# A change to a kernel

A Trainium2 kernel in raw Bass for eight cores. Each change is traced through the code before it is run; then its result is given, and at the end why.

## The inputs

From the reference program:

~~~python
D_MODEL = 1024
BATCH = 8
SEQ = 4096
DEPTH = 2
N_MIXERS = 2
D_FF = 2816
D_PLE = 256
CONV_WIDTH = 3
RET_HEADS = 4
RET_QK_DIM = D_MODEL // RET_HEADS
RET_V_DIM = 2 * RET_QK_DIM
RET_CHUNK = 128
ROPE_BASE = 10000.0
NORM_EPS = 1e-6
N_CONV_LAYERS = (DEPTH + N_MIXERS - 1) // N_MIXERS
N_RET_LAYERS = DEPTH // N_MIXERS
N_NORMS = 8
FFN1_PRE, FFN1_POST, MIX_PRE, MIX_POST, FFN2_PRE, FFN2_POST, PLE_PRE, PLE_POST = range(N_NORMS)
kernel_name = "hybrid_shortconv_retention_macaron"
def setup_inputs(seed: int = 0) -> dict:
    key = jax.random.key(seed)
    ks = jax.random.split(key, 16)
    f32 = jnp.float32
    def w(k, shape, fan_in):
        return jax.random.normal(k, shape, f32) * (fan_in ** -0.5)
    ret_in_width = 2 * RET_HEADS * RET_QK_DIM + 2 * RET_HEADS * RET_V_DIM
    return {
        "x": jax.random.normal(ks[0], (BATCH, SEQ, D_MODEL), f32),
        "p": jax.random.normal(ks[1], (DEPTH, BATCH, SEQ, D_PLE), f32),
        "norm_g": 1.0 + 0.05 * jax.random.normal(ks[2], (DEPTH, N_NORMS, D_MODEL), f32),
        "ffn1_w_gate": w(ks[3], (DEPTH, D_MODEL, D_FF), D_MODEL),
        "ffn1_w_up": w(ks[4], (DEPTH, D_MODEL, D_FF), D_MODEL),
        "ffn1_w_down": w(ks[5], (DEPTH, D_FF, D_MODEL), D_FF),
        "ffn2_w_gate": w(ks[6], (DEPTH, D_MODEL, D_FF), D_MODEL),
        "ffn2_w_up": w(ks[7], (DEPTH, D_MODEL, D_FF), D_MODEL),
        "ffn2_w_down": w(ks[8], (DEPTH, D_FF, D_MODEL), D_FF),
        "conv_w_in": w(ks[9], (N_CONV_LAYERS, D_MODEL, 3 * D_MODEL), D_MODEL),
        "conv_w": w(ks[10], (N_CONV_LAYERS, CONV_WIDTH, D_MODEL), CONV_WIDTH),
        "conv_w_out": w(ks[11], (N_CONV_LAYERS, D_MODEL, D_MODEL), D_MODEL),
        "ret_w_in": w(ks[12], (N_RET_LAYERS, D_MODEL, ret_in_width), D_MODEL),
        "ret_w_out": w(ks[13], (N_RET_LAYERS, RET_HEADS * RET_V_DIM, D_MODEL), RET_HEADS * RET_V_DIM),
        "ple_w_proj": w(ks[14], (DEPTH, D_PLE, D_MODEL), D_PLE),
        "ple_w_gate": w(ks[15], (DEPTH, D_MODEL, D_MODEL), D_MODEL),
    }
~~~

## The kernel

This version passes the check below. Parts that the changes do not touch are left out, as marked.

~~~python
import numpy as np
import concourse.bass as bass
import concourse.mybir as mybir
from concourse.bass_utils import run_bass_kernel_spmd
F32 = mybir.dt.float32
BF16 = mybir.dt.bfloat16
AF = mybir.ActivationFunctionType
ALU = mybir.AluOpType
P = 128
D = 1024
KC = D // P
DFF = 2816
FC = DFF // P
DPLE = 256
TT = 512
NB = TT // P
# ... lines 17 to 21 left out
N_CORES = 8
SEQ = 4096
NT = SEQ // TT
NBLK = SEQ // P
# ... lines 26 to 28 left out
SUBS = [("ffn", 0, 1, FFN1_POST, (0, MIX_PRE)), ("conv", 0, 0, MIX_POST, (0, FFN2_PRE)),
        ("ffn", 0, 2, FFN2_POST, (0, PLE_PRE)), ("ple", 0, 0, PLE_POST, (1, FFN1_PRE)),
        ("ffn", 1, 1, FFN1_POST, (1, MIX_PRE)), ("ret", 1, 0, MIX_POST, (1, FFN2_PRE)),
# ... lines 32 to 41 stand in the diff
    return [("pg", l, k) for k in range(KC)] + [("pp", l, k) for k in range(2)]
# ... lines 43 to 53 left out
SETF = FC // 2
SET = 7
STAGE = 2
SCRA = 7
# ... lines 58 to 64 stand in the diff
    plan = []
    def w(stage, units):
        assert len(units) % 2 == 0
        plan.extend(("w", tuple(units[i:i + 2]), stage) for i in range(0, len(units), 2))
# ... lines 69 to 78 stand in the diff
    def ple(l, stage):
        room(("px", l, 0), stage, 8)
# ... lines 81 to 104 left out
        self.unit = {}
# ... lines 106 to 138 left out
def hid_buffer(p):
    return p % 3 if p < NPAIR - 2 else 0 if p == NPAIR - 2 else 2
def hid_before(p):
    return max(n for n in range(p) if hid_buffer(n) == hid_buffer(p))
def schedule(ring):
    steps = []
    stage = [0]
    pace = [0, 0]
# ... lines 147 to 150 left out
    def stage_to(n):
        while staged[0] < min(n, len(names)):
            add("ls", staged[0])
            staged[0] += 1
    def stage_next():
        n = staged[0]
        if n < len(names) and n < staged[1] + STAGE and n > 0 and names[n][1] == names[n - 1][1]:
            stage_to(n + 1)
    normed = [0] * (LAST + 2)
    def add(*s):
        steps.append(s)
        if s[0] == "tail":
            normed[s[1] + 1] += 1
    def pump(most, held=None, ahead=False):
        while ring.next < len(ring.entries) and most > 0:
            ent = ring.entries[ring.next]
            if ent["stage"] > stage[0] + (1 if ahead else 0):
                return
            if any(o["left"] for o in ent["before"]):
                return
            if ent["name"][0] == "px" and ent["name"][2] < NT - 3 and normed[sub_of("ple", ent["name"][1], 0)] < NB * (ent["name"][2] + 1):
                return
            most -= 1
            ent["on"] = True
            ring.next += 1
            if ent["kind"] == "w":
                add("w", ent["id"], held or holder[0])
            elif ent["kind"] == "q":
                stage_to(ent["src"] + 1)
                add("q", ent["id"])
                staged[1] += 1
            elif ent["name"][0] == "p":
                add("p", *ent["name"][1:])
            elif ent["name"][0] == "px" and ent["name"][2] < NT - 3:
                add("px", ent["name"][1], ent["name"][2])
            elif ent["name"][0] == "hid":
                add("hl", ent["name"][1], ent["name"][2])
    def need_unit(u):
        ent = ring.unit[u][0] if u in ring.unit else ring.set[u] if u in ring.set else ring.room[u]
        while not ent["on"]:
            n = ring.next
            pump(1, None, True)
            assert ring.next > n, u
    def done(u):
        ent = ring.unit[u][0] if u in ring.unit else ring.set[u] if u in ring.set else ring.room[u]
        ent["left"] -= 1
# ... lines 197 to 199 left out
        pace[0] = 0 if t == 0 else 1 if t == NT - 1 else 3
    def tick(loads=True):
        stage_next()
        if not loads:
            pace[1] -= 1
        else:
            pump(2 if pace[0] else 1)
        pace[1] += 1
        if loads and pace[0] and pace[1] % pace[0] == 0:
            pump(2 if pace[0] == 1 else 1, None, True)
        for q in pend:
            q[0] -= 1
        due = [q for q in pend if q[0] <= 0]
        pend[:] = [q for q in pend if q[0] > 0]
        for q in due:
            add(*q[1])
# ... lines 216 to 228 stand in the diff
            for f in range(SETF):
                need_unit(("g", i, a, f))
# ... lines 231 to 241 stand in the diff
                    if f == 1:
# ... lines 243 to 249 stand in the diff
                    pump(1, None, True)
                elif k == 0 or f % 2 == 0:
                    pump(1)
            if s == NQ - 1:
# ... lines 254 to 306 stand in the diff
            need_unit(("hid", i, j))
        add("hl", i, 2)
        for part in range(3):
# ... lines 310 to 491 left out
        stage[0] = 9
# ... lines 493 to 525 left out
    add("xl", "pre", 0, 0)
# ... lines 527 to 541 stand in the diff
        stage[0] = STAGE_OF[i]
        pace[0] = 0
        after = SUBS[i + 1][0] if not last else None
# ... lines 545 to 559 left out
def xn_buffer(i, tag):
    kind = SUBS[i][0]
    if kind == "ffn":
        return (tag + SHIFT[i]) % 4
    if tag == 0 and kind != "ple":
        return 4
    if kind == "conv":
        return tag % 2
# ... lines 568 to 581 stand in the diff
        self.parts, self.quad = {}, {}
        self.hidden, self.hload = {}, {}
        self.rg, self.ro = Tally(), Tally()
        self.xb, self.xl_before, self.xout = {}, {}, {}
        self.xn = {}
        self.pair, self.freed = {}, []
        xbs, xouts, xns = [], [0] * 4, [0] * 5
        hids, hls = [0] * 4, [0] * 3
        def take(key, *frees):
            n = len(self.freed)
            self.pair[key] = n
            self.freed.append(frees)
        def store(i, bi):
            s = self.xb["res", i, bi][0]
            xouts[s] += 16
# ... lines 597 to 617 stand in the diff
                if s[3] == 0:
                    self.ts.mark(s[1:3])
            elif k == "q":
                name = ring.entries[s[1]]["name"]
                before = list(self.parts.values())[-1] if self.parts else (0, 0, 0)
# ... lines 623 to 631 stand in the diff
            elif k == "dq":
                self.dq.mark(s[1:])
# ... lines 634 to 691 left out
            elif k == "ro":
                take(s, ("xsum", len(self.post) + 1))
                self.ro.mark(s[1:])
# ... lines 695 to 709 stand in the diff
            return ("cow", self.cow[1, u[1]]) if u[1] < KC - 1 else ("co", self.co[1, NT - 1, NB - 1])
# ... lines 711 to 723 left out
    def set_left(self, name):
        if name[0] == "g":
            return [("gm", 7 * self.gq[name[1], name[2], NQ - 1, name[3]])]
        _, i, j = name
        return [("dqw", self.dqw[i, j])] if j < SETF - 1 else [("dm", 7 * self.dq[i, NPAIR - 1])]
# ... lines 729 to 737 stand in the diff
        return self.set_left(o["name"]) if o["kind"] == "q" else self.room_left(o["name"])
# ... lines 739 to 750 left out
def sub_of(kind, l, w):
    return next(i for i, s in enumerate(SUBS) if s[0] == kind and s[1] == l and s[2] == w)
def build(T=SEQ):
# ... lines 754 to 757 left out
    C = Counts(steps, ring)
    ENT = ring.entries
    SETS = list(ring.set)
    def din(name, shape):
        return nc.dram_tensor(name, list(shape), F32, kind="ExternalInput").ap()
# ... lines 763 to 775 left out
    xn_d = nc.dram_tensor("xn", [T, D], BF16, kind="Internal").ap()
    hid_d = nc.dram_tensor("hid", [NT, 2, P, FC, 2 * P], BF16, kind="Internal").ap()
# ... lines 778 to 782 left out
    def sbuf(name, shape, dt):
        return enter(nc.sbuf_tensor(name, [P] + list(shape), dt))
    xb = sbuf("xb", [4, D], F32)
    xo = sbuf("xo", [2, D], BF16)
    gr = sbuf("gr", [3, D], F32)
    junky = sbuf("junky", [D], BF16)
    junkx = sbuf("junkx", [D], BF16)
    stat = sbuf("stat", [32], F32)
    negh = sbuf("negh", [1], F32)
    ident = sbuf("ident", [P], BF16)
# ... lines 793 to 797 left out
    gtmp = sbuf("gtmp", [6, TT], F32)
# ... lines 799 to 801 left out
    psum = enter(nc.psum_tensor("ps", [P, 8, 512], F32))
    psum16 = psum.bitcast(BF16)
    def view(ap, shape):
        if len(shape) == 2:
            return ap.rearrange("p (a b) -> p a b", a=shape[0])
        if len(shape) == 3:
            return ap.rearrange("p (a b c) -> p a b c", a=shape[0], b=shape[1])
        return ap
# ... lines 810 to 819 left out
    def room_b16(name, off, *shape):
        n = int(np.prod(shape))
        at = ring.room[name]["slot"] * CELL + off // 2
        return view(wring[:, at:at + n], shape)
    def unit(u):
# ... lines 825 to 841 stand in the diff
        return {1: tbuf[2], 2: x0[:, 0:4], 3: x1[:, 0:4], 4: tbuf[0], 5: x1[:, 4:8],
# ... lines 843 to 852 left out
    stage = [view(stg[:, j], (2, 2, TT)) for j in range(STAGE)]
# ... lines 854 to 874 left out
    on = [gtmp[:, 2 + 2 * j:4 + 2 * j].rearrange("p a b -> p (a b)").bitcast(BF16).rearrange("p (n e) -> p n e", n=NB) for j in range(2)]
# ... lines 876 to 885 left out
    BS, BO, BP, BD = 0, 1, 3, 6
# ... lines 887 to 892 left out
    def pair_of(key):
        return 2 * (C.pair[key] % 4)
    def both(b):
# ... lines 896 to 908 stand in the diff
    s_w = [enter(nc.semaphore("s_w%d" % j)) for j in range(NLOAD)]
    s_stg = [enter(nc.semaphore("s_stg%d" % j)) for j in range(STAGE)]
    s_hst = [enter(nc.semaphore("s_hst%d" % j)) for j in range(4)]
    s_hld = [enter(nc.semaphore("s_hld%d" % j)) for j in range(3)]
    s_xin = [enter(nc.semaphore("s_xin%d" % j)) for j in range(4)]
    s_xout = [enter(nc.semaphore("s_xout%d" % j)) for j in range(4)]
    s_xno = [enter(nc.semaphore("s_xno%d" % j)) for j in range(2)]
    s_xni = [enter(nc.semaphore("s_xni%d" % j)) for j in range(5)]
# ... lines 917 to 919 left out
    s_ktm = [enter(nc.semaphore("s_ktm%d" % j)) for j in range(2)]
# ... lines 921 to 936 stand in the diff
        for o in ent["before"]:
            for name, n in C.left(o):
                eng.wait_ge(S[name], n)
    def tables_free(eng, j):
        for bi in range(NBLK - 4 + 2 * j, NBLK - 2 + 2 * j):
# ... lines 942 to 948 left out
    def tensor(pe):
        def landed(u):
            ent = ring.unit[u][0]
            pe.wait_ge(s_w[ent["sem"]], ent["landed"])
# ... lines 953 to 977 stand in the diff
            k = NQ * a + s
            b0, b1 = pair_of(("gq", *key, 0)), pair_of(("gq", *key, 1))
            x = moving(i, k)
            w = weight_set("g", *key[:2], f)
            ts = 5 * (C.ts[i, k] - 1)
# ... lines 983 to 989 stand in the diff
            products = ((5, W5, b0 + 1, True, 0), (4, W4, b1, True, 3), (1, W1, b0, True, 4), (6, W6, b1 + 1, True, 1),
                        (3, W3, b0 + 1, False, 2), (2, W2, b1, False, 0), (7, W7, b0, False, 5))
            for n, (operand, wk, bank, begin, summed_at) in enumerate(products):
# ... lines 993 to 998 left out
                for c in range(4):
                    ins = pe.matmul(psum[:, bank], w[:, wk, c * P:(c + 1) * P], x[operand][:, c], start=begin and c == 0, stop=c == 3,
                                    skip_group_check=True)
                ins.then_inc(S["gm"], 1)
        def down(i, p):
            q = C.dq[i, p]
            b0, b1 = pair_of(("dq", i, p, 0)), pair_of(("dq", i, p, 1))
# ... lines 1006 to 1101 left out
        pj = [0]
# ... lines 1103 to 1201 left out
        def gates(t, c):
# ... lines 1203 to 1210 left out
            wt = unit(("rg", c))
            for k in range(KC):
                ins = pe.matmul(psum[:, bb + c % 2], wt[:, k * P:(k + 1) * P], xn[0][:, k], start=k == 0, stop=k == KC - 1)
            ins.then_inc(S["rg"], 1)
        def ret_out(i, t, n):
            b = pair_of(("ro", i, t, n))
            banks_free(("ro", i, t, n))
            for c in range(4 * H):
# ... lines 1219 to 1222 left out
                wt = unit(("ro", c))
                for hf in range(2):
                    ins = pe.matmul(psum[:, b + hf], yr[c // 8][:, c % 8, n * P:(n + 1) * P], wt[:, hf * 512:(hf + 1) * 512],
                                    start=c == 0, stop=c == 4 * H - 1)
                if c == 4 * H - 1:
                    ins.then_inc(S["ro"], 1)
                elif t == NT - 1 and n == NB - 1:
# ... lines 1230 to 1251 stand in the diff
                down(*s[1:])
            elif k == "ci":
# ... lines 1254 to 1271 left out
    def scalar(act):
        def pre_squares(r, slot):
            if r > 1:
                act.wait_ge(S["xsq"], r - 1)
            act.activation(junkx[:], xb[:, slot], AF.Square, scale=1.0 / 32.0,
                           accum_out=stat[:, 12 + r % 4:13 + r % 4]).then_inc(S["xsq"], 1)
        def down_squares(i, bi):
            q = C.post[i, bi]
            act.wait_ge(S["fix"], 4 * C.dq[i, bi // 2] - (0 if bi % 2 else 2))
            if q > 1:
                act.wait_ge(S["ysq"], q - 1)
            else:
                act.wait_ge(S["warm"], 1)
            act.activation(junky[:], both(pair_of(("dq", i, bi // 2, bi % 2))), AF.Square, scale=2.0 / 32.0,
# ... lines 1286 to 1293 stand in the diff
                act.wait_ge(S["oso%d" % (hd % 2)], 16 * (hd // 2))
            act.wait_ge(S["or"], c + 1)
            act.activation(on[hd % 2][:, n], psum[:, BO + n % 2], AF.Copy,
                           scale=stat[:, 28 + c % 2:29 + c % 2]).then_inc(S["on"], 1)
# ... lines 1298 to 1303 left out
        def half(c, j):
# ... lines 1305 to 1308 left out
            else:
                g = 2 * n + j
                u = 8 * NT * H + g
                act.wait_ge(S["pj"], u + 1)
                act.wait_ge(S["k0"], 2 * NT * H)
# ... lines 1314 to 1328 stand in the diff
            if k == "first":
                n = s[1]
# ... lines 1331 to 1361 stand in the diff
                if q > 2:
                    act.wait_ge(S["hq"], 2 * (q - 2))
                act.wait_ge(S["gm"], 7 * (q - 1) + 1)
                act.activation(m5[q % 2], psum[:, b0 + 1], AF.Copy).then_inc(S["gc"], 1)
                act.wait_ge(S["gm"], 7 * (q - 1) + 2)
                act.activation(m4[q % 2], psum[:, b1], AF.Copy).then_inc(S["gc"], 1)
# ... lines 1368 to 1371 left out
                before = s[1:]
# ... lines 1373 to 1376 left out
            elif k == "q":
# ... lines 1378 to 1382 left out
                for at, src in ((W4, w[:, 1, 1]), (W3, w[:, 0, 0])) if name[0] == "g" else ((W5, w[:, 1, 1]), (W2, w[:, 0, 0])):
# ... lines 1384 to 1393 stand in the diff
                q = C.dq[i, p]
# ... lines 1395 to 1404 stand in the diff
                        act.wait_ge(S["fix"], 4 * (q - 2))
                    act.wait_ge(S["dm"], 7 * (q - 1) + 1)
                    act.activation(m5[p % 2], psum[:, b0 + 1], AF.Copy).then_inc(S["dmc"], 1)
                elif part == 1:
                    act.wait_ge(S["dm"], 7 * (q - 1) + 2)
                    act.activation(m4[p % 2], psum[:, b1], AF.Copy).then_inc(S["dmc"], 1)
# ... lines 1411 to 1486 left out
            elif k == "rg":
# ... lines 1488 to 1494 left out
                act.activation(sgb[n % 4], psum[:, pair_of(("rg", t, c - c % 2)) + c % 2], AF.Silu).then_inc(S["gs"], 1)
    def vector(dve):
# ... lines 1497 to 1504 stand in the diff
            dve.scalar_tensor_tensor(out=xo[:, (r - 1) % 2], in0=xb[:, slot], scalar=stat[:, 20 + r % 4:21 + r % 4],
                                     in1=gr[:, gs], op0=ALU.mult, op1=ALU.mult).then_inc(S["xo"], 1)
        def post(i, bi, y):
            q = C.post[i, bi]
            slot, landed = C.xb["res", i, bi]
            gs, gn = gain_slot(1 + 2 * i)
# ... lines 1511 to 1516 left out
            dve.tensor_tensor(out=xb[:, slot], in0=y, in1=xb[:, slot], op=ALU.add).then_inc(S["xsum"], 1)
        def turn_first(hd, g, j):
# ... lines 1519 to 1522 left out
            cs = cst[t % 2]
# ... lines 1524 to 1553 left out
        def gated_early(g):
# ... lines 1555 to 1557 left out
            dve.tensor_tensor(out=yr[0][:, g], in0=sga[g % 3], in1=ot[:, g], op=ALU.mult).then_inc(S["gy"], 1)
        rot2 = [None]
        dve.memset(negh[:], -0.5).then_inc(S["init"], 1)
# ... lines 1561 to 1581 stand in the diff
                tags = [xn_buffer(i, 2 * n), xn_buffer(i, 2 * n + 1)]
# ... lines 1583 to 1592 stand in the diff
                        b, c = C.xout[o[1], o[2]]
                        dve.wait_ge(s_xout[b], c)
                    else:
                        dve.wait_ge(S["gm"], 7 * C.gq[i, (n - 2) // NQ, (n - 2) % NQ, SETF - 1])
# ... lines 1597 to 1610 left out
            elif k == "gq":
                i, a, t, f = s[1:]
                q = C.gq[s[1:]]
                b0, b1 = pair_of((*s, 0)), pair_of((*s, 1))
                r5, r1 = m5[q % 2], m1[q % 2]
                gm, gf, gl = 7 * (q - 1), 4 * (q - 1), 2 * (q - 1)
# ... lines 1617 to 1621 left out
                dve.tensor_tensor(out=r1, in0=r1, in1=psum[:, b1], op=ALU.subtract).then_inc(S["gf"], 1)
                dve.wait_ge(S["gf"], gf + 2)
                dve.tensor_tensor(out=r1, in0=psum[:, b1 + 1], in1=r1, op=ALU.add).then_inc(S["gf"], 1)
                dve.wait_ge(S["gm"], gm + 7)
# ... lines 1626 to 1632 stand in the diff
                elif first < 4:
                    for bi in (NBLK - 2, NBLK - 1):
                        j, c = xn_stored(i, bi)
                        dve.wait_ge(s_xno[j], c)
                else:
# ... lines 1638 to 1647 stand in the diff
                name = ent["name"]
# ... lines 1649 to 1658 left out
            elif k == "sum":
                i, p, part = s[1:]
# ... lines 1661 to 1715 left out
                dve.tensor_copy(out=u[:, 0:2], in_=halo[:, m]).then_inc(S["ch0"], 1)
                dve.wait_ge(S["ci2"], c)
                dve.wait_ge(S["cc"], c)
                dve.tensor_tensor(out=u[:, 2:TT + 2], in0=tmp, in1=psum[:, b + 1], op=ALU.mult).then_inc(S["cu"], 1)
                dve.wait_ge(S["cu"], c)
                dve.tensor_copy(out=halo[:, m], in_=u[:, TT:TT + 2]).then_inc(S["ch"], 1)
# ... lines 1722 to 1729 left out
                dve.tensor_tensor(out=bvt[:, m], in0=tmp, in1=psum[:, bb], op=ALU.mult).then_inc(S["bv"], 1)
# ... lines 1731 to 1799 left out
    def gpsimd(pool):
# ... lines 1801 to 1807 left out
        def post(i, bi):
            q = C.post[i, bi]
            eps = 4.0 * EPS if SUBS[i][0] == "ffn" else EPS
            rsqrt(q % 4, 4 + q % 4, 8 + q % 4, eps, "ysq", q, None, "ya", "yr")
        def pre(i, bi):
# ... lines 1813 to 1824 stand in the diff
                    pool.wait_ge(S[name], n)
# ... lines 1826 to 1910 left out
    def sync(sp):
# ... lines 1912 to 1917 stand in the diff
                    sp.wait_ge(S["yn"], C.post[(o - 1) // 2, NBLK - 1])
                else:
                    sp.wait_ge(S["xo"], max(C.pre[o // 2, b] for b in range(NBLK)))
            sp.dma_start(out=gr[:, gs], in_=ng_d[l, n]).then_inc(s_gr[gs], 16)
        def load_x(kind, i, bi):
            slot, _ = C.xb[kind, i, bi]
            o = C.xl_before[kind, i, bi]
            if o is not None:
                if o[0] == "pre":
                    sp.wait_ge(S["xo"], C.pre[0, o[2]])
                else:
                    os_, on_ = C.xout[o[1], o[2]]
# ... lines 1930 to 1936 stand in the diff
                sp.wait_ge(s_xout[fs], fn)
# ... lines 1938 to 1940 left out
            sp.dma_start(out=xb[:, slot], in_=blk(x_d if i == 0 else xs_d, bi)).then_inc(s_xin[slot], 16)
# ... lines 1942 to 1948 left out
        def load_xn(i, tag):
            kind = SUBS[i][0]
            b, _ = C.xn[i, tag]
            t = tag
# ... lines 1953 to 1963 stand in the diff
                    elif tag < 3:
                        sp.wait_ge(S["ci0"], C.ci[i - 1, NT - 3 + tag, KC - 1])
                    else:
                        sp.wait_ge(S["co"], C.co[i - 1, NT - 1, NB - 1])
# ... lines 1968 to 2009 left out
        def load_hidden(i, p):
# ... lines 2011 to 2019 stand in the diff
            hidden_stored(sp, i, p // 2)
            sp.dma_start(out=hid[i, hid_buffer(p)], in_=hid_d[p // 2, p % 2]).then_inc(s_hld[hid_buffer(p)], 16)
        def store_x(i, bi):
            slot, _ = C.xb["res", i, bi]
            sp.wait_ge(S["xsum"], C.post[i, bi])
            sp.dma_start(out=blk(y_d if i == LAST else xs_d, bi), in_=xb[:, slot]).then_inc(s_xout[slot], 16)
        def store_xn(i, bi):
            s, n = xn_stored(i, bi)
            sp.wait_ge(S["xo"], C.pre[i, bi])
            sp.dma_start(out=blk(xn_d, bi), in_=xo[:, s]).then_inc(s_xno[s], 16)
# ... lines 2030 to 2034 left out
        def turn_k(hd):
# ... lines 2036 to 2038 left out
            if hd >= 2:
                sp.wait_ge(S["bd"], 4 * hd - 4)
# ... lines 2041 to 2043 left out
        for s in steps:
# ... lines 2045 to 2052 stand in the diff
                load_xn(*s[1:])
            elif k == "px":
# ... lines 2055 to 2057 left out
            elif k == "small":
                sp.dma_start(out=cw[:], in_=cw_d).then_inc(S["small"], 16)
# ... lines 2060 to 2067 stand in the diff
                    store_xn(s[1] + 1, s[2])
            elif k == "pe":
# ... lines 2070 to 2105 left out
        for slot in range(4):
# ... lines 2107 to 2113 left out
    for cm in reversed(cms):
        cm.__exit__(None, None, None)
    return nc
def make_consts(T):
# ... lines 2118 to 2132 left out
    cs = np.stack([np.cos(ang), np.sin(ang), -np.sin(ang)], axis=1).astype(f32)
    return {"c_ident": np.eye(P, dtype=f32), "c_mask": mask.reshape(P, H * P), "c_dk": dk, "c_eq": eq, "c_cs": cs}
def pack_weights(w):
    out = []
    def cols(m, c0, n):
# ... lines 2138 to 2146 stand in the diff
            return w["conv_w_out"][0][u[1] * P:(u[1] + 1) * P]
# ... lines 2148 to 2168 left out
    def cols(m, c0, n):
        return m[:, c0:c0 + n].reshape(-1, P, n).transpose(1, 0, 2).reshape(P, -1)
# ... lines 2171 to 2202 left out
    res = run_bass_kernel_spmd(nc, in_maps_of(inputs, SEQ, N_CORES), core_ids=list(range(N_CORES)), trace=False)
    out = np.stack([np.asarray(r["y"]) for r in res.results], axis=0)
    return out.astype(np.float32)
~~~

## The check

Each version is built for the chip and then run in the instruction-level simulator with its race detector on. The run must end, and the outputs must be finite and agree with the reference within bounds. A version can fail by a data race, a semaphore race, a deadlock, NaN or inf, wrong values, a read of memory that it has not written, or a refusal by the build. The simulator fills memory that was never written with NaN and refuses most reads of bytes that still belong to an earlier tile.

## Change 1, to the kernel above

~~~diff
--- before.py
+++ after.py
@@ -32,10 +32,7 @@
         ("ffn", 1, 2, FFN2_POST, (1, PLE_PRE)), ("ple", 1, 0, PLE_POST, None)]
 LAST = len(SUBS) - 1
 STAGE_OF = (0, 2, 3, 5, 6, 8, 10, 12)
-FIRST_LAG = 13
 SHIFT = {0: 0, 2: 3, 4: 0, 6: 3}
-def ffn_units(l, w):
-    return [("gu", w, l, f, g) for f in range(FC) for g in (0, 1)]
 def conv_units():
     return [("ci", m, j) for m in range(KC) for j in (1, 2, 0)] + [("co", m) for m in range(KC)]
 def ple_units(l):
@@ -58,7 +55,6 @@
 SCRB = 4
 NPX = 5
 NPAIR = NBLK // 2
-QUADS = (2, 4, 6)
 NQ = NT // 2
 ON_POOL = {"g": 3, "d": 2}
 def weight_plan():
@@ -69,10 +65,7 @@
     def room(name, stage, cells):
         plan.append(("s", name, stage, cells))
     def ffn(i, l, k, stage):
-        if i in QUADS:
-            plan.extend(("q", ("g", i, a, f), stage) for a in (0, 1) for f in range(SETF))
-        else:
-            w(stage, ffn_units(l, k))
+        plan.extend(("q", ("g", i, a, f), stage) for a in (0, 1) for f in range(SETF))
         room(("hid", i, 1), stage + 1, FC // 2)
         room(("hid", i, 0), stage + 1, FC // 2)
         plan.extend(("q", ("d", i, j), stage + 1) for j in range(SETF))
@@ -216,13 +209,6 @@
     def flush():
         while pend:
             tick(False)
-    def gate_up(i, l, w, t, f):
-        for g in (0, 1):
-            need_unit(("gu", w, l, f, g))
-        add("gu", i, t, f)
-        if t == NT - 1:
-            for g in (0, 1):
-                done(("gu", w, l, f, g))
     def quads(i):
         for k in range(2 * NQ):
             a, s = divmod(k, NQ)
@@ -231,11 +217,20 @@
                 add("gq", i, a, s, f)
                 if s == NQ - 1 and f > 0:
                     done(("g", i, a, f - 1))
+                n = SETF * k + f
+                if i == 0 and n < NBLK - 2 * NB:
+                    if 2 * NB + 2 + n < NBLK:
+                        add("xl", "pre", 0, 2 * NB + 2 + n)
+                    add("pre", 2 * NB + n)
                 if k < 2 * NQ - 1:
-                    if f in (1, 3):
-                        add("xn", i, 2 * (k + 1) + (f == 3))
-                    if f >= SETF - 4 and f != SETF - 3:
-                        add("ts", i, k + 1, max(f - SETF + 3, 0))
+                    first = i == 0 and k == 0
+                    early, late = (4, 8) if first else (1, 6 if i == 0 else 3)
+                    if f in (early, late):
+                        add("xn", i, 2 * (k + 1) + (f == late))
+                    if f == (SETF - 2 if first else SETF - 4):
+                        add("ts", i, k + 1, 0)
+                    if f >= SETF - 2:
+                        add("ts", i, k + 1, f - SETF + 3)
                 else:
                     if 1 <= f < 4:
                         add("xl", "res", i, f - 1)
@@ -243,7 +238,7 @@
                         need_unit(("hid", i, 0))
                     if 5 <= f < 8:
                         add("sum", i, 0, f - 5)
-                if k == 1 and f == 4:
+                if i > 0 and k == 1 and f == 4:
                     add("gain", 2 + 2 * i)
                 tick(False)
                 if k == 2 * NQ - 1:
@@ -254,53 +249,13 @@
                 done(("g", i, a, SETF - 1))
         add("xl", "res", i, 3)
     def first_sums(i, part):
-        if i in QUADS:
+        if SUBS[i][0] == "ffn":
             add("ts", i, 0, part)
     def ffn(i, l, w, nxt, after):
-        if i in QUADS:
-            quads(i)
-        for s in range(0 if i in QUADS else NT // 2):
-            t = 2 * s
-            lag = FIRST_LAG if i == 0 and s == 0 else 0
-            pace[0] = 0 if s == 0 else 1 if s == NT // 2 - 1 else 3
-            for f in range(FC + lag):
-                if f < FC:
-                    gate_up(i, l, w, t, f)
-                if i == 0 and s == 0:
-                    if 2 <= f < 6:
-                        add("hold", f)
-                        add("xl", "pre", 0, NB + f - 2)
-                    if 7 <= f < 11:
-                        add("pre", NB + f - 7)
-                    if 8 <= f < 12:
-                        add("turn", f - 8)
-                    if f == 14:
-                        add("hold", f)
-                    if 18 <= f < 26:
-                        add("pre", 2 * NB + f - 18)
-                    if 14 <= f < 22:
-                        add("xl", "pre", 0, 2 * NB + f - 14)
-                    if f == 14:
-                        add("gain", 1)
-                        add("gain", 2)
-                    if f in (25, 30):
-                        add("xn", 0, 2 if f == 25 else 3)
-                elif i == 0 and t + 2 < NT:
-                    if 4 <= f < 12:
-                        add("pre", (t + 2) * NB + f - 4)
-                    if f < 8:
-                        add("xl", "pre", 0, (t + 2) * NB + f)
-                    if f in (12, 16):
-                        add("xn", 0, t + 2 + (f == 16))
-                if f >= lag:
-                    gate_up(i, l, w, t + 1, f - lag)
-                if t + 2 == NT and 13 <= f < 21 and f % 2 == 1:
-                    add("xl", "res", i, (f - 13) // 2)
-                if t + 2 == NT and f == FC - 4:
-                    need_unit(("hid", i, 0))
-                    for part in range(3):
-                        add("sum", i, 0, part)
-                tick()
+        quads(i)
+        if i == 0:
+            add("gain", 1)
+            add("gain", 2)
         for j in range(SETF):
             need_unit(("d", i, j))
         for j in range(2):
@@ -527,15 +482,20 @@
     add("gain", 0)
     for n in range(1, NB):
         add("xl", "pre", 0, n)
-    for n in range(NB):
+    for n in range(2 * NB):
+        if n == 1:
+            stage_to(1)
+        if n == 3:
+            stage_to(2)
         add("first", n)
-        if n == 0:
-            pump(1, "lead")
-        if n == 2:
-            pump(1, "held")
-        if n == 3:
-            pump(8, "held")
-    add("fcopy", NB - 1)
+        if n + NB < 2 * NB + 2:
+            add("xl", "pre", 0, n + NB)
+        if n in (4, 6):
+            need_unit(("g", 0, 0, n // 2 - 2))
+            stage_next()
+    add("fcopy", 2 * NB - 1)
+    for part in range(3):
+        add("ts", 0, 0, part)
     add("small",)
     for i, (kind, l, w, npost, pre) in enumerate(SUBS):
         last = pre is None
@@ -568,14 +528,12 @@
     if kind == "ple":
         return 2 if tag == NT - 2 else 3
     return tag % 2 if tag < NT else 0
-def hidden_buffer(t, f):
-    return t % 2 * 2 + f // 2 % 2
 class Tally(dict):
     def mark(self, key):
         self[key] = len(self) + 1
 class Counts:
     def __init__(self, steps, ring):
-        self.gu, self.dq, self.ci, self.co, self.pm = Tally(), Tally(), Tally(), Tally(), Tally()
+        self.dq, self.ci, self.co, self.pm = Tally(), Tally(), Tally(), Tally()
         self.post, self.pre = Tally(), Tally()
         self.dqw, self.cow, self.pmw, self.row = Tally(), Tally(), Tally(), Tally()
         self.sums, self.sets, self.gq, self.ts = Tally(), Tally(), Tally(), Tally()
@@ -597,21 +555,15 @@
             self.xout[i, bi] = (s, xouts[s])
         for s in steps:
             k = s[0]
-            if k == "gu":
-                self.gu.mark(s[1:])
-                take(s, ("hh", len(self.gu)))
-                if s[3] % 2:
-                    b = hidden_buffer(*s[2:])
-                    hids[b] += 16
-                    self.hidden[s[1], s[2], s[3] // 2] = (b, hids[b])
-            elif k == "turn":
-                take(s, ("fx", NB + s[1] + 1))
+            if k == "hl":
+                hls[hid_buffer(s[2])] += 16
+                self.hload[s[1:]] = hls[hid_buffer(s[2])]
             elif k == "gq":
                 self.gq.mark(s[1:])
                 q = len(self.gq)
                 take((*s, 0), ("hq", 2 * q - 1))
                 take((*s, 1), ("hq", 2 * q))
-                b = (q - 1) % 4
+                b = (q - 1) % (3 if s[1] == 0 else 4)
                 hids[b] += 16
                 self.quad[s[1:]] = (b, hids[b])
             elif k == "ts":
@@ -623,9 +575,6 @@
                 self.sets.mark(name)
                 n = ON_POOL[name[0]]
                 self.parts[name] = (before[0] + n, before[1] + 5 - n, before[2] + 2)
-            elif k == "hl":
-                hls[hid_buffer(s[2])] += 16
-                self.hload[s[1:]] = hls[hid_buffer(s[2])]
             elif k == "sum":
                 if s[3] == 0:
                     self.sums.mark(s[1:3])
@@ -695,15 +644,12 @@
                 if s[2] == NT - 1 and s[3] == NB - 1:
                     for c in range(4 * H - 1):
                         self.row.mark(c)
-        self.first_freed = [(("fx", n + 1),) for n in range(4)]
+        self.first_freed = [(("fx", NB + n + 1),) for n in range(4)]
     def before(self, key):
         n = self.pair[key]
         return self.freed[n - 4] if n >= 4 else self.first_freed[n]
     def unit_left(self, u):
         k = u[0]
-        if k == "gu":
-            i = sub_of("ffn", u[2], u[1])
-            return "up", self.gu[i, NT - 1, u[3]]
         if k == "ci":
             return "ci0", self.ci[1, NT - 1, u[1]]
         if k == "co":
@@ -729,9 +675,7 @@
     def set_formed(self, name):
         return list(zip(("qw", "qd", "qa"), self.parts[name]))
     def rows_read(self, i, k):
-        if i in QUADS:
-            return "gm", 7 * self.gq[i, k // NQ, k % NQ, SETF - 1]
-        return "up", self.gu[i, 2 * (k - NQ) + 1, FC - 1]
+        return "gm", 7 * self.gq[i, k // NQ, k % NQ, SETF - 1]
     def left(self, o):
         if o["kind"] == "w":
             return [self.unit_left(u) for u in o["name"]]
@@ -825,17 +769,21 @@
         at = ring.unit[u][1]
         return wring[:, at:at + UNIT]
     xn = [scr_b16(8192 * j, KC, TT) for j in range(4)] + [view(stg[:, 0].bitcast(BF16), (KC, TT))]
-    sg = [gtmp[:, j] for j in range(2)]
-    hs = [gtmp[:, 2 + j].bitcast(BF16).rearrange("p (h f t) -> p h f t", h=2, f=2) for j in range(4)]
     m5 = [gtmp[:, j] for j in range(2)]
     m4 = [gtmp[:, 2 + j] for j in range(2)]
     m1 = [gtmp[:, 4 + j] for j in range(2)]
     hid = {(i, j): room_b16(("hid", i, j), 0, FC, 2 * P) for i in (0, 2, 4, 6) for j in range(2)}
     for i in (0, 2, 4, 6):
         hid[i, 2] = view(tb[:, 0:FC * 2 * P], (FC, 2 * P))
-    hsq = [view(ap, (2, 2, 2 * P)) for ap in (junky[:], junkx[:], xo[:, 0], xo[:, 1])]
+    hsq = {(0, 0): junky[:], (0, 1): gr[:, 2, 0:512].bitcast(BF16), (0, 2): gr[:, 2, 512:1024].bitcast(BF16)}
+    for i in (2, 4, 6):
+        for j, ap in enumerate((junky[:], junkx[:], xo[:, 0], xo[:, 1])):
+            hsq[i, j] = ap
+    hsq = {key: view(ap, (2, 2, 2 * P)) for key, ap in hsq.items()}
     tbuf = [view(tb[:, 4 * TT * j:4 * TT * (j + 1)], (4, TT)) for j in range(3)]
     def spare(i):
+        if i == 0:
+            return view(gr[:, 1].bitcast(BF16), (4, TT))
         return view(xb[:, C.xb["res", i, 3][0]].bitcast(BF16), (4, TT))
     def moving(i, k):
         x0, x1 = xn[xn_buffer(i, 2 * k)], xn[xn_buffer(i, 2 * k + 1)]
@@ -896,13 +844,13 @@
         return psum[:, b:b + 2].rearrange("p a b -> p (a b)")
     S = {}
     for name in (
-            "tr", "gate", "up", "dm", "ci1", "ci0", "ci2", "co", "pgm", "pm", "pj", "sk", "bd", "in", "rg", "ro",
+            "tr", "dm", "ci1", "ci0", "ci2", "co", "pgm", "pm", "pj", "sk", "bd", "in", "rg", "ro",
             "dqw", "cow", "pmw", "row",
             "qw", "qd", "qa", "sv", "hsum", "fix", "dmc",
             "gm", "gc", "gv", "gf", "gl", "hq", "tsum",
-            "warm", "ysq", "xsq", "fx", "sg", "cc", "cm", "sgm", "v", "on", "osq", "sb", "gs",
+            "warm", "ysq", "xsq", "fx", "cc", "cm", "sgm", "v", "on", "osq", "sb", "gs",
             "ya", "yr", "xa", "xr", "oa", "or",
-            "init", "yn", "xsum", "xo", "hh", "ch0", "cu", "ch", "c1", "c2", "bv", "e",
+            "init", "yn", "xsum", "xo", "ch0", "cu", "ch", "c1", "c2", "bv", "e",
             "st", "sup", "rb0", "rc", "rb1", "rbk", "k1", "k0", "gy",
             "id", "small", "mask", "ot", "oso0", "oso1"):
         S[name] = enter(nc.semaphore("s_" + name))
@@ -921,16 +869,11 @@
     s_cs = [enter(nc.semaphore("s_cs%d" % j)) for j in range(2)]
     def xn_stored(i, bi):
         n = C.pre[i, bi] - 1
-        return n % 2, 16 * ((n - 2 * NB) // 2 + 1)
+        return n % 2, 16 * (n // 2 + 1)
     def hidden_stored(eng, i, t):
-        if i in QUADS:
-            for f in range(SETF - 4, SETF):
-                b, n = C.quad[i, 1, t // 2, f]
-                eng.wait_ge(s_hst[b], n)
-        else:
-            for f in (SETF - 2, SETF - 1):
-                b, n = C.hidden[i, t, f]
-                eng.wait_ge(s_hst[b], n)
+        for f in range(SETF - 4, SETF):
+            b, n = C.quad[i, 1, t // 2, f]
+            eng.wait_ge(s_hst[b], n)
     def staged(eng, n):
         eng.wait_ge(s_stg[n % STAGE], 16 * (n // STAGE + 1))
     def set_free(eng, ent):
@@ -953,25 +896,6 @@
         def banks_free(key):
             for name, n in C.before(key):
                 pe.wait_ge(S[name], n)
-        def gate_up(i, t, f):
-            _, l, w, _, _ = SUBS[i]
-            b = pair_of(("gu", i, t, f))
-            xt = xn[xn_buffer(i, t)]
-            if f == 0 and (i, t) == (0, 1):
-                pe.wait_ge(S["fx"], 2 * NB)
-            elif f == 0 and (i, t) != (0, 0):
-                s, n = C.xn[i, t]
-                pe.wait_ge(s_xni[s], n)
-            if f == 0 and (i, t) == (0, 0):
-                pe.wait_ge(S["fx"], NB)
-            banks_free(("gu", i, t, f))
-            for g in (0, 1):
-                if t == 0:
-                    landed(("gu", w, l, f, g))
-                wt = unit(("gu", w, l, f, g))
-                for k in range(KC):
-                    ins = pe.matmul(psum[:, b + g], wt[:, k * P:(k + 1) * P], xt[:, k], start=k == 0, stop=k == KC - 1)
-                ins.then_inc(S["up" if g else "gate"], 1)
         def quad(i, a, s, f):
             key = (i, a, s, f)
             q = C.gq[key]
@@ -983,7 +907,9 @@
             if s == 0:
                 for name, n in C.set_formed(("g", i, a, f)):
                     pe.wait_ge(S[name], n)
-            if f == 0:
+            if f == 0 and (i, k) == (0, 0):
+                pe.wait_ge(S["fx"], 2 * NB)
+            elif f == 0:
                 for tag in (2 * k, 2 * k + 1):
                     b, n = C.xn[i, tag]
                     pe.wait_ge(s_xni[b], n)
@@ -1230,22 +1156,14 @@
                     ins.then_inc(S["row"], 1)
         for s in steps:
             k = s[0]
-            if k == "turn":
-                pe.wait_ge(S["xo"], C.pre[0, NB + s[1]])
-                banks_free(s)
-                for m in range(KC):
-                    ins = pe.transpose(psum16[:, pair_of(s), m * P:(m + 1) * P], xo[:, s[1] % 2, m * P:(m + 1) * P], ident[:])
-                ins.then_inc(S["tr"], 1)
-            elif k == "first":
+            if k == "first":
                 n = s[1]
                 if n == 0:
                     pe.wait_ge(S["id"], 16)
                 pe.wait_ge(S["xo"], n + 1)
                 for m in range(KC):
-                    ins = pe.transpose(psum16[:, 2 * n, m * P:(m + 1) * P], xo[:, n % 2, m * P:(m + 1) * P], ident[:])
+                    ins = pe.transpose(psum16[:, 2 * (n % NB) + n // NB, m * P:(m + 1) * P], xo[:, n % 2, m * P:(m + 1) * P], ident[:])
                 ins.then_inc(S["tr"], 1)
-            elif k == "gu":
-                gate_up(*s[1:])
             elif k == "gq":
                 quad(*s[1:])
             elif k == "dq":
@@ -1286,8 +1204,8 @@
                            accum_out=stat[:, q % 4:q % 4 + 1]).then_inc(S["ysq"], 1)
         def first_copy(m):
             act.wait_ge(S["tr"], m + 1)
-            act.activation(xn[0][:, :, m * P:(m + 1) * P],
-                           psum16[:, 2 * m].rearrange("p (k t) -> p k t", k=KC), AF.Copy).then_inc(S["fx"], 1)
+            act.activation(xn[m // NB][:, :, m % NB * P:(m % NB + 1) * P],
+                           psum16[:, 2 * (m % NB) + m // NB].rearrange("p (k t) -> p k t", k=KC), AF.Copy).then_inc(S["fx"], 1)
         def scaled_out(c):
             hd, n = divmod(c, NB)
             if n == 0 and hd >= 2:
@@ -1314,15 +1232,11 @@
                 if g >= 3:
                     act.wait_ge(S["gy"], g - 2)
                 act.activation(sga[g % 3], psum[:, proj_bank(u)], AF.Silu).then_inc(S["gs"], 1)
-        def store_hidden(i, t, f):
-            b, n = C.hidden[i, t, f // 2]
-            act.wait_ge(S["hh"], C.gu[i, t, f])
-            act.dma_start(out=hid_d[t, :, :, f - 1:f + 1].rearrange("h p f t -> p h f t"), in_=hs[b]).then_inc(s_hst[b], 16)
         def store_quad(i, a, s, f):
             b, n = C.quad[i, a, s, f]
             act.wait_ge(S["hq"], 2 * C.gq[i, a, s, f])
             act.dma_start(out=hid_d[2 * s:2 * s + 2, :, :, SETF * a + f].rearrange("t h p e -> p t h e"),
-                          in_=hsq[b]).then_inc(s_hst[b], 16)
+                          in_=hsq[i, b]).then_inc(s_hst[b], 16)
         before = None
         for s in steps:
             k = s[0]
@@ -1331,31 +1245,18 @@
                 if n == 0:
                     act.wait_ge(S["init"], 1)
                     act.activation(junky[:, 0:1], negh[:], AF.Square).then_inc(S["warm"], 1)
-                act.wait_ge(s_xin[n], 16)
-                pre_squares(n + 1, n)
+                slot, landed = C.xb["pre", 0, n]
+                act.wait_ge(s_xin[slot], landed)
+                pre_squares(n + 1, slot)
                 if n > 1:
                     first_copy(n - 2)
-            elif k == "turn":
-                act.wait_ge(S["tr"], NB + s[1] + 1)
-                act.activation(xn[1][:, :, s[1] * P:(s[1] + 1) * P],
-                               psum16[:, pair_of(s)].rearrange("p (k t) -> p k t", k=KC), AF.Copy).then_inc(S["fx"], 1)
             elif k == "fcopy":
-                first_copy(NB - 2)
-                first_copy(NB - 1)
+                first_copy(s[1] - 1)
+                first_copy(s[1])
             elif k == "pre":
                 slot, n = C.xb["pre", 0, s[1]]
                 act.wait_ge(s_xin[slot], n)
                 pre_squares(C.pre[0, s[1]], slot)
-            elif k == "gu":
-                c = C.gu[s[1:]]
-                b = pair_of(s)
-                act.wait_ge(S["gate"], c)
-                if c > 2:
-                    act.wait_ge(S["hh"], c - 2)
-                act.activation(sg[c % 2], psum[:, b], AF.Silu).then_inc(S["sg"], 1)
-                if before is not None and before[2] % 2:
-                    store_hidden(*before)
-                before = s[1:]
             elif k == "gq":
                 q = C.gq[s[1:]]
                 b0, b1 = pair_of((*s, 0)), pair_of((*s, 1))
@@ -1384,10 +1285,7 @@
                     act.activation(o[:, at], src, AF.Copy).then_inc(S["qa"], 1)
             elif k == "sum":
                 if s[2] == 1 and s[3] == 0:
-                    if s[1] in QUADS:
-                        store_quad(*before)
-                    else:
-                        store_hidden(*before)
+                    store_quad(*before)
                     before = None
             elif k == "cp":
                 i, p, part = s[1:]
@@ -1395,10 +1293,7 @@
                 b0, b1 = pair_of(("dq", i, p, 0)), pair_of(("dq", i, p, 1))
                 if part == 0:
                     if p == 0:
-                        if i in QUADS:
-                            act.wait_ge(S["hq"], 2 * C.gq[i, 1, NQ - 1, SETF - 1])
-                        else:
-                            act.wait_ge(S["hh"], C.gu[i, NT - 1, FC - 1])
+                        act.wait_ge(S["hq"], 2 * C.gq[i, 1, NQ - 1, SETF - 1])
                         hidden_stored(act, i, NT - 2)
                         hidden_stored(act, i, NT - 1)
                     elif p > 1:
@@ -1497,8 +1392,8 @@
         def pre_scale(r, slot, gain):
             if 3 <= r <= 2 * NB + 2:
                 dve.wait_ge(S["tr"], r - 2)
-            elif r > 2 * NB + 2:
-                dve.wait_ge(s_xno[(r - 1) % 2], 16 * ((r - 2 * NB - 3) // 2 + 1))
+            if r >= 3:
+                dve.wait_ge(s_xno[(r - 1) % 2], 16 * ((r - 3) // 2 + 1))
             gs, gn = gain_slot(gain)
             dve.wait_ge(s_gr[gs], gn)
             dve.wait_ge(S["xr"], r)
@@ -1561,21 +1456,9 @@
         for s in steps:
             k = s[0]
             if k == "first":
-                pre_scale(s[1] + 1, s[1], 0)
+                pre_scale(s[1] + 1, C.xb["pre", 0, s[1]][0], 0)
             elif k == "pre":
                 pre_scale(C.pre[0, s[1]], C.xb["pre", 0, s[1]][0], 0)
-            elif k == "gu":
-                c = C.gu[s[1:]]
-                b = pair_of(s)
-                i, t, f = s[1:]
-                dve.wait_ge(S["up"], c)
-                dve.wait_ge(S["sg"], c)
-                if f % 2 == 0:
-                    hb, hn = C.hidden[i, t, f // 2]
-                    if hn > 16:
-                        dve.wait_ge(s_hst[hb], hn - 16)
-                dve.tensor_tensor(out=hs[hidden_buffer(t, f)][:, :, f % 2], in0=sg[c % 2].rearrange("p (h t) -> p h t", h=2),
-                                  in1=psum[:, b + 1].rearrange("p (h t) -> p h t", h=2), op=ALU.mult).then_inc(S["hh"], 1)
             elif k == "ts":
                 i, n, part = s[1:]
                 x = moving(i, n)
@@ -1583,10 +1466,15 @@
                 b11, b21, b12, b22 = xn[tags[0]][:, 0:4], xn[tags[0]][:, 4:8], xn[tags[1]][:, 0:4], xn[tags[1]][:, 4:8]
                 ts = 5 * (C.ts[i, n] - 1)
                 if part == 0:
-                    for j in range(2):
-                        b, c = C.xn[i, 2 * n + j]
-                        dve.wait_ge(s_xni[b], c)
-                    if n == 0:
+                    if (i, n) == (0, 0):
+                        dve.wait_ge(S["fx"], 2 * NB)
+                    else:
+                        for j in range(2):
+                            b, c = C.xn[i, 2 * n + j]
+                            dve.wait_ge(s_xni[b], c)
+                    if i == 0 and n < 2:
+                        pass
+                    elif n == 0:
                         dve.wait_ge(S["dm"], 7 * C.dq[i - 2, NPAIR - 1])
                     elif n == 1:
                         o = C.xl_before["res", i, 3]
@@ -1626,7 +1514,11 @@
                 dve.tensor_tensor(out=r5, in0=psum[:, b0], in1=r5, op=ALU.add).then_inc(S["gf"], 1)
                 b, n = C.quad[s[1:]]
                 first = q - C.gq[i, 0, 0, 0]
-                if first == 0:
+                if i == 0 and first < 3:
+                    dve.wait_ge(S["warm"], 1)
+                elif i == 0:
+                    dve.wait_ge(s_hst[b], n - 16)
+                elif first == 0:
                     dve.wait_ge(S["ysq"], C.post[i - 1, NBLK - 1])
                 elif first == 1:
                     dve.wait_ge(S["xsq"], C.pre[i, NBLK - 1])
@@ -1638,10 +1530,10 @@
                     dve.wait_ge(s_hst[b], n - 16)
                 dve.wait_ge(S["gl"], gl + 1)
                 dve.wait_ge(S["gf"], gf + 3)
-                dve.tensor_tensor(out=hsq[b][:, 1], in0=psum[:, b0 + 1].rearrange("p (h t) -> p h t", h=2),
+                dve.tensor_tensor(out=hsq[i, b][:, 1], in0=psum[:, b0 + 1].rearrange("p (h t) -> p h t", h=2),
                                   in1=r1.rearrange("p (h t) -> p h t", h=2), op=ALU.mult).then_inc(S["hq"], 1)
                 dve.wait_ge(S["gl"], gl + 2)
-                dve.tensor_tensor(out=hsq[b][:, 0], in0=psum[:, b1].rearrange("p (h t) -> p h t", h=2),
+                dve.tensor_tensor(out=hsq[i, b][:, 0], in0=psum[:, b1].rearrange("p (h t) -> p h t", h=2),
                                   in1=r5.rearrange("p (h t) -> p h t", h=2), op=ALU.mult).then_inc(S["hq"], 1)
             elif k == "q":
                 ent = ENT[s[1]]
@@ -1813,12 +1705,7 @@
             r = C.pre[i, bi]
             rsqrt(12 + r % 4, 16 + r % 4, 20 + r % 4, EPS, "xsq", r, None, "xa", "xr")
         def load(ent, held):
-            if held == "lead":
-                pool.wait_ge(s_xin[0], 16)
-            elif held == "held":
-                for n in range(NB - 1):
-                    pool.wait_ge(s_xin[n], 16)
-            elif held == "cs":
+            if held == "cs":
                 pool.wait_ge(s_cs[0], 16)
             for o in ent["before"]:
                 for name, n in C.left(o):
@@ -1912,6 +1799,11 @@
         def load_gain(j):
             l, n = (0, FFN1_PRE) if j == 0 else (SUBS[(j - 1) // 2][1], SUBS[(j - 1) // 2][3]) if j % 2 else SUBS[j // 2 - 1][4]
             gs, _ = gain_slot(j)
+            if j in (1, 2):
+                name, m = C.rows_read(0, 2 * NQ - 1)
+                sp.wait_ge(S[name], m)
+            if j == 2:
+                hidden_stored(sp, 0, NT - 1)
             if j >= 3:
                 o = j - 3
                 if o % 2:
@@ -1930,7 +1822,7 @@
                     sp.wait_ge(s_xout[os_], on_)
                     if o[1] != LAST:
                         sp.wait_ge(S["xo"], C.pre[o[1] + 1, o[2]])
-            if i in QUADS and bi == 3:
+            if SUBS[i][0] == "ffn" and i > 0 and bi == 3:
                 sp.wait_ge(S["gm"], 7 * C.gq[i, 1, NQ - 1, SETF - 1] - 3)
             if i > 0:
                 fs, fn = C.xout[i - 1, bi]
@@ -1953,11 +1845,9 @@
             if kind == "ffn":
                 before = SUBS[i - 1][0] if i > 0 else None
                 t = tag % NT
-                if tag >= 4 and i in QUADS:
+                if tag >= 4:
                     name, n = C.rows_read(i, tag // 2 - 2)
                     sp.wait_ge(S[name], n)
-                elif tag >= 4:
-                    sp.wait_ge(S["up"], C.gu[i, tag - 4, FC - 1])
                 elif before == "conv":
                     if tag == 0:
                         sp.wait_ge(S["dm"], 7 * C.dq[i - 2, NPAIR - 1])
@@ -2011,9 +1901,8 @@
             if p < 2:
                 room_free(("hid", i, p))
             elif p == 2:
-                if i in QUADS:
-                    name, n = C.rows_read(i, 2 * NQ - 1)
-                    sp.wait_ge(S[name], n)
+                name, n = C.rows_read(i, 2 * NQ - 1)
+                sp.wait_ge(S[name], n)
             else:
                 sp.wait_ge(S["dm"], 7 * C.dq[i, hid_before(p)] - 3)
                 sp.wait_ge(S["hsum"], 5 * C.sums[i, hid_before(p)])
@@ -2045,8 +1934,6 @@
             k = s[0]
             if k == "gain":
                 load_gain(s[1])
-            elif k == "hold":
-                sp.wait_ge(S["gate"], C.gu[0, 0, s[1]])
             elif k == "xl":
                 load_x(*s[1:])
             elif k == "xn":
@@ -2060,8 +1947,9 @@
                 sp.dma_start(out=dkh[:], in_=c_dk).then_inc(S["small"], 16)
                 sp.dma_start(out=eq[:], in_=c_eq).then_inc(S["small"], 16)
             elif k == "pre":
-                if s[1] >= 2 * NB:
-                    store_xn(0, s[1])
+                store_xn(0, s[1])
+            elif k == "first":
+                store_xn(0, s[1])
             elif k == "tail":
                 store_x(*s[1:])
                 if s[1] != LAST:
@@ -2138,9 +2026,6 @@
         return m[:, c0:c0 + n].reshape(-1, P, n).transpose(1, 0, 2).reshape(P, -1)
     def one(u):
         k = u[0]
-        if k == "gu":
-            m = w["ffn%d_w_%s" % (u[1], "up" if u[4] else "gate")][u[2]]
-            return cols(m, u[3] * P, P)
         if k == "ci":
             return cols(w["conv_w_in"][0], u[2] * D + u[1] * P, P)
         if k == "co":
~~~

### Trace

1. Hunks in diff order.
- Constants: `FIRST_LAG`, `ffn_units` and `QUADS` go; `weight_plan` gives every ffn 22 "g" sets.
- `quads`: for i=0 adds `xl`/`pre` steps, new trips for `xn` and `ts`, and no `gain` step.
- `ffn`: the old gate/up loop goes; `gain` 1 and 2 follow `quads(0)`.
- Lead-in: eight `first` steps, `stage_to`, `need_unit` for two sets, then `ts` 0.
- `Counts`: `gu`, `turn` and the filling of `hidden` go; `quad` uses 3 buffers for i=0; `first_freed` moves to fx 5..8.
- Views: `hsq` keyed by i, with junky and halves of gr slot 2 for i=0; `spare(0)` is gr slot 1.
- Semaphores gate, up, sg, hh go; `xn_stored` becomes `n // 2 + 1`; `hidden_stored` keeps only the quad form.
- PE, ACT, DVE: `gu`/`turn` code goes; first transposes use eight banks; Pool's `load` loses its `lead` and `held` waits.
- sync: new waits in `load_gain`, stores for `first`, `hold` gone.

2. Lead-in PSUM. `2 * (n % NB) + n // NB` gives banks 0,2,4,6,1,3,5,7 for n=0..7, each used once. `first_copy` reads the same bank and writes `xn[m // NB]`. Pair n is freed at fx n+5, the copy of block n+4, which is the later of its two banks. `quad` at (0,0) also waits `fx` 8. No conflict here.

3. xo reuse. `pre_scale` for r≥3 waits `s_xno[(r-1)%2]` at 16*((r-3)//2+1). At r=3 that is 16 on buffer 0: the store of block 0, `xn_stored` n=0. At r=10 it is 64 on buffer 1, store n=7. The transpose wait covers r=3..10 with tr 1..8. Both readers of xo are covered.

4. Do x loads and xn rows keep up? In the lead-in blocks 4..9 load after `first` 0..5; each `load_x` waits `xo` for the block that held the slot. In `quads`, n=11k+f runs `pre` 8+n. Tag 2 is asked for at n=4 (blocks 8..11, n=0..3), tag 3 at n=8 (n=4..7), tag 4 at n=12 (n=8..11), tag 5 at n=17, tag 6 at n=23, tag 7 at n=28 (last block 31 at n=23). Every producing step precedes its load, and tags ≥4 wait `rows_read(i, tag // 2 - 2)`. Second-pass tags 8.. read rows 0.. of xn_d, which `first` now stores. Orders hold.

5. hsq for i=0: `gr[:, 2, 0:512].bitcast(BF16)` is 1024 elements, equal to junky and to (2,2,256). First three uses wait `warm`, which covers the only earlier junky write; later ones wait `s_hst[b]` at n-16. Are 88 quads a problem for i=2? 88 % 4 = 0, so b restarts at 0 with `first` 0, matching its branches. Each store on one buffer is issued after the earlier one was awaited, so the counts are unambiguous.

6. gr slots. Slot 1 is the spare; `gain` 1 waits `gm` of the last quad, after every matmul reader. Slot 2 holds hidden pieces; `gain` 2 runs `hidden_stored(sp, 0, NT - 1)`, which waits stores f=7..10 of (a=1, s=3). Memory is protected. When is store f=10 issued, and can sync afford to stand there?

7. ACT stores the previous quad at each `gq`, so f=10 is stored only at `if s[2] == 1 and s[3] == 0: store_quad(*before)`, the `sum` step of p=1, part 0. Inside `quads` only `add("sum", i, 0, f - 5)` occurs, p=0. In `ffn` the order is `quads(i)`, `gain` 1, `gain` 2, then `need_unit(("d", i, j))` for all eleven j, the hid rooms, `hl` 2, and the next `for part in range(3)` loop. So the f=10 store sits on ACT behind every "d" set's `q` step that precedes p=1.

8. Are all "d" sets, with their staged loads, emitted before `gain` 2? Plan order after the g sets is room hid 1, room hid 0, d 0..10, stage 1. With `stage[0]` 0, plain `pump(1)` stops at stage 1, so these start only in k=7, where `pump(1, None, True)` runs once per f. d10 at least comes from the `need_unit` loop, after `gain` 2.

9. Could the loads have been staged ahead? g sets take staging 0..21, d0..d10 take 22..32. At f=10 `tick` calls `stage_next`, and it advances only while n < `staged[1]` + 2. The load of d10, number 32, is emitted at the latest by `stage_to` in the `need_unit` loop, and possibly only there, after `gain` 2.

10. Which queue issues `ls`? That dispatch line is left out. The target is `stg`, an F32 buffer (`stg[:, 0].bitcast(BF16)`) fed from F32 inputs, so a plain copy suits a hardware queue; the `sync` function takes the printed plain loads, and ACT is busy with compute. Taking sync: its queue stands at `gain` 2 until s_hst shows the f=10 store. ACT stands at `q` for d10, whose copies need the staged weights, until load 32. If it is emitted only in that loop, load 32 is behind `gain` 2 on sync. ACT's `sum` p=1 store is behind that `q`. In that case the loop closes.

11. Does another issuer break it? Each engine runs its own instruction stream and meets others only through semaphores (the Trainium skill, "Trainium Architecture — The Big Picture"), so no other queue can issue the missing store or load. If load 32 comes only after `gain` 2, only an `ls` issued by Pool or ACT would free the cycle. Other sync waits look safe: `hl` 0 and 1 wait stores of s=0, and `gain` 1 waits only `gm`.

12. Remaining removals: `gate_up` waits go with their buffers; the `m5`, `m4`, `m1` views share gtmp, reused under `hq`. `load_gain` for j=3 waits `xo` of all i=0 blocks, unchanged.

13. Forecast: the memory and semaphore counts checked close. The `gain` 2 wait on the last hidden store appears to stop sync ahead of a staged weight load that ACT needs before it can issue that store; on that queue assignment, and with load 32 emitted only after `gain` 2, it hangs on every schedule. The residual doubts are the unprinted `ls` dispatch and where load 32 is emitted.

Verdict before the run: it deadlocks (chance of passing: 27 in 100).

### Result

The version passed the check. It also gave the right result on a Trainium2 chip.

## Why change 1 passed

A near version deadlocked:

~~~text
DeadlockException: Deadlock detected!
simulate(): machine quiescent with 5 timeline(s) still parked — deadlock:
  Core 0: SP waits for an instruction of its own.
  Core 0: SP is stuck at I-57091 (EventSemaphore, just before kernel.py:1890): s_xno1 (Sem221) is 176 and must be >= 192. SP I-57096 (DMACopy, kernel.py:1917) would add 16, but comes 5 instructions after this wait, on the same engine; 116 more instructions would add to it.
[cut]
~~~

From that version to this one:

~~~diff
--- before.py
+++ after.py
@@ -225,6 +225,7 @@
                 if k < 2 * NQ - 1:
                     first = i == 0 and k == 0
-                    if f in ((4, 8) if first else (1, 3)):
-                        add("xn", i, 2 * (k + 1) + (f == (8 if first else 3)))
+                    early, late = (4, 8) if first else (1, 6 if i == 0 else 3)
+                    if f in (early, late):
+                        add("xn", i, 2 * (k + 1) + (f == late))
                     if f == (SETF - 2 if first else SETF - 4):
                         add("ts", i, k + 1, 0)
~~~

The fragile place is sync's order of `xn` loads against row stores in `quads(0)`. Sync issues both: `store_xn(0, s[1])` for `pre`, and `load_xn`, which must find its rows stored. `add("pre", 2 * NB + n)` with n = 11k + f stores block 8+n. Tag 5 reads blocks 20 to 23, and block 23 is stored at n=15.

In the near version f=3 places tag 5 at n=14, one trip too early. `xn_stored` gives block 23 buffer 1 and 16*(23//2+1) = 192. The message says SP waits for `s_xno1` at 192 with 176, the eleven stores of the odd blocks 1 to 21, and that the next increment is five instructions later on the same engine. The match to tag 5 is arithmetic; the message gives no tag.

`early, late = (4, 8) if first else (1, 6 if i == 0 else 3)` moves tag 5 to n=17, after n=15. The others hold: tag 2 at 4 (last block 11 at n=3), tag 3 at 8 (n=7), tag 4 at 12 (n=11), tag 6 at 23 (n=19), tag 7 at 28 (n=23).

The rule comes from the message and the code: one engine's queue cannot wait for a store it issues later.

The trace in hindsight. Step 10 went wrong. It said "Taking sync" for the `ls` steps, although their dispatch line is left out, and step 13 rested the verdict on that. An F32 staging buffer does not name an issuing engine; `gpsimd` also has a `load`, and ACT also issues DMAs. Step 7 stands on the printed lines: the last `g` store is issued at `sum` with p=1. But load 32 comes before `gain` 2: in k=7 d0..d8 have their `q` step at f=1..9, so `staged[1]` is 31 at the f=10 `tick` and `stage_next` emits that load there. So the cycle of step 10 would not have closed even with sync as issuer, and the pass does not show who issues `ls`; no printed line says which. Step 11 named that exception itself, yet step 13 still forecast a hang.

Step 4 was sound: it recounted tags 2 to 7 against the stores, with tag 5 at n=17, and that is the place the near version broke. It did not say how thin the margin is: one trip earlier than n=15 hangs.

To carry over. When a change interleaves row stores and the loads that read them back on one queue, list for each load the trip that issues its last store, and check that it comes earlier; do not rest a hang on an issuing engine that is not printed.
